# A change to a kernel

A Trainium2 kernel in raw Bass. Each change is traced through the code before it is run; then its result is given, and at the end why.

## The inputs

From the reference program:

~~~python
D_MODEL = 1024
BATCH = 1
SEQ = 256
DEPTH = 2
DEC_BATCH = 8
DEC_SEQ = 4
PAST_LEN = 2048
PAGE_SIZE = 128
CHUNK = 128
N_GROUPS_A = 8
D_A = 1024
GROUP_A = D_A // N_GROUPS_A
D_B = 1024
CONV_W = 3
D_PLE = 256
N_KEYS = 128
N_EXPERTS = N_KEYS * N_KEYS
PEER_HEADS = 8
D_QUERY = 256
D_HALF = D_QUERY // 2
TOPK = 16
PEER_BLOCK = 256
EPS = 1e-6
D_IN = 2 * D_A + 3 * D_B + 2 * D_MODEL
kernel_name = 'hybrid_gmlp_shortconv_peer_decoder_step'
_drawn_inputs = setup_inputs
def setup_inputs(seed: int = 0) -> dict:
    key = jax.random.key(seed)
    ks = jax.random.split(key, 32)
    f32 = jnp.float32
    nrm = lambda k, s, sc: (jax.random.normal(k, s, f32) * sc).astype(f32)
    gain = lambda k, s: 1.0 + 0.02 * jax.random.normal(k, s, f32)
    return {
        'x_prompt': nrm(ks[0], (BATCH, SEQ, D_MODEL), 1.0),
        'x_sample': nrm(ks[1], (DEC_BATCH, DEC_SEQ, D_MODEL), 1.0),
        'state_conv': nrm(ks[2], (DEPTH, DEC_BATCH, CONV_W - 1, D_B), 1.0),
        'p_prompt': nrm(ks[3], (DEPTH, BATCH, SEQ, D_PLE), 1.0),
        'p_sample': nrm(ks[4], (DEPTH, DEC_BATCH, DEC_SEQ, D_PLE), 1.0),
        'ln1': gain(ks[5], (DEPTH, D_MODEL)),
        'w_in': nrm(ks[6], (DEPTH, D_MODEL, D_IN), D_MODEL ** -0.5),
        'ln_v': gain(ks[7], (DEPTH, D_A)),
        'w_s': nrm(ks[8], (DEPTH, N_GROUPS_A, CHUNK, CHUNK), CHUNK ** -0.5),
        'b_s': gain(ks[9], (DEPTH, N_GROUPS_A, CHUNK)),
        'conv_w': nrm(ks[10], (DEPTH, CONV_W, D_B), CONV_W ** -0.5),
        'w_a': nrm(ks[11], (DEPTH, D_A, D_MODEL), D_A ** -0.5),
        'w_b': nrm(ks[12], (DEPTH, D_B, D_MODEL), D_B ** -0.5),
        'w_o': nrm(ks[13], (DEPTH, D_MODEL, D_MODEL), D_MODEL ** -0.5),
        'ln2': gain(ks[14], (DEPTH, D_MODEL)),
        'w_q': nrm(ks[15], (DEPTH, D_MODEL, PEER_HEADS * D_QUERY), D_MODEL ** -0.5),
        'k1': nrm(ks[16], (DEPTH, N_KEYS, D_HALF), D_HALF ** -0.5),
        'k2': nrm(ks[17], (DEPTH, N_KEYS, D_HALF), D_HALF ** -0.5),
        'u_tab': nrm(ks[18], (DEPTH, N_EXPERTS, D_MODEL), D_MODEL ** -0.5),
        'v_tab': nrm(ks[19], (DEPTH, N_EXPERTS, D_MODEL), PEER_HEADS ** -0.5),
        'ln3': gain(ks[20], (DEPTH, D_MODEL)),
        'w_pg': nrm(ks[21], (DEPTH, D_MODEL, D_MODEL), D_MODEL ** -0.5),
        'w_ple': nrm(ks[22], (DEPTH, D_PLE, D_MODEL), D_PLE ** -0.5),
        'ln_f': gain(ks[23], (D_MODEL,)),
    }
def setup_inputs(seed=0):
    import zlib
    import numpy as np
    out = dict(_drawn_inputs(seed))
    spreads = {}
    factors = {'ln3': 19.532, 'ln_f': 8.435}
    for name, (base, spread) in spreads.items():
        noise = np.random.default_rng([zlib.crc32(name.encode()), seed]).standard_normal(out[name].shape)
        drawn = base * np.exp(spread * noise) if base else spread * noise
        out[name] = __import__('jax').numpy.asarray(drawn.astype(out[name].dtype))
    for name, factor in factors.items():
        out[name] = (out[name] * factor).astype(out[name].dtype)
    return out
~~~

## The kernel

This version passes the check below. Parts that the changes do not touch are left out, as marked.

~~~python
import concourse.bass as bass
from concourse import mybir
from contextlib import ExitStack
P = 128
DEPTH = 2
D = 1024
C = D // P
SEQ, DEC_B, DEC_S = 256, 8, 4
DEC = DEC_B * DEC_S
T = SEQ + DEC
CHUNK = 128
GROUPS = 8
HEADS = 8
KEYS = 128
TOPK = 16
D_PLE = 256
CP = D_PLE // P
EPS = 1e-6
TT = 96
NT = T // TT
ROUTES = NT * HEADS
EXT = 2 + SEQ + DEC_B * (2 + DEC_S)
SEGS = ["v", "u", "c", "x", "b", "ga", "gb"]
Q_IN = 0
Q_A = 14
Q_B = 16
Q_O = 18
Q_Q = 20
Q_U = 24
Q_V = Q_U + KEYS // 4
Q_PG = Q_V + KEYS // 4
Q_PLE = Q_PG + 2
QUADS = Q_PLE + 1
UNITS = 4 * QUADS
U_TOP = 12
U_ONLY = 2
U_MIX = KEYS // 4 - U_TOP - U_ONLY
E_MIX = 4 * (U_TOP + U_ONLY)
EVACS = UNITS - KEYS
NORMS = 4
PREPS = 7
F32 = mybir.dt.float32
F32R = mybir.dt.float32r
U32 = mybir.dt.uint32
ALU = mybir.AluOpType
ACT = mybir.ActivationFunctionType
AX = mybir.AxisListType
LOWEST = -3.0e38
def hybrid_trunk(nc, stream, x_in, pe_in, conv_in, gains_in, ws_in, ws_blk_in, bias_in, keys_in,
                 y_out, conv_out, v_out):
    ctx = ExitStack()
    with ctx:
        def sb(name, shape, dt, where=ctx):
            return where.enter_context(nc.sbuf_tensor(name, shape, dt))
        def sem(name):
            return ctx.enter_context(nc.semaphore(name))
        raw = sb("raw", [P, 4, D], F32)
        w_hi = sb("w_hi", [P, 2, D], F32R)
        w_lo = sb("w_lo", [P, 2, D], F32R)
        h_hi = sb("h_hi", [P, C, T], F32R)
        h_lo = sb("h_lo", [P, C, T], F32R)
        gains = sb("gains", [P, DEPTH, 8, C], F32)
        iota = sb("iota", [P, P], F32)
        ident = sb("ident", [P, P], F32)
        ones = sb("ones", [P, P], F32)
        eps = sb("eps", [P, 1], F32)
        routeT = sb("routeT", [P, 3, T], F32)
        hot1 = sb("hot1", [P, 4, P], F32)
        hot2 = sb("hot2", [P, 4, P], F32)
        act_u = sb("act_u", [P, 2, T], F32)
# ... lines 71 to 84 left out
        after = sb("after", [P, C, 2 + 2 * DEC_B], F32, mixer)
        mixer.close()
        routing = ExitStack()
        scores = sb("scores", [TT, ROUTES, 2, KEYS], F32, routing)
        row = sb("row", [TT, 2, KEYS], F32, routing)
        top = sb("top", [TT, TOPK], F32, routing)
        cut = sb("cut", [TT, 2, KEYS], F32, routing)
        cand = sb("cand", [TT, TOPK, TOPK], F32, routing)
        cand2 = sb("cand2", [TT, TOPK, TOPK], F32, routing)
        hit = sb("hit", [TT, 2, TOPK, TOPK], F32, routing)
        best = sb("best", [TT, 2, TOPK], F32, routing)
        besti = sb("besti", [TT, 2, TOPK], U32, routing)
        bestf = sb("bestf", [TT, 2, TOPK], F32, routing)
        pick = sb("pick", [TT, TOPK], U32, routing)
        pick2 = sb("pick2", [TT, 2, TOPK], U32, routing)
        pickf = sb("pickf", [TT, 2, TOPK], F32, routing)
        route = sb("route", [TT, 3, ROUTES, TOPK], F32, routing)
        total = sb("total", [TT, ROUTES], F32, routing)
        keys = sb("keys", [P, 2, KEYS], F32, routing)
        routing.close()
        front.close()
        mat = sb("mat", [P, KEYS, T], F32)
        sq = ext[:, :, 0:T]
        ps = ctx.enter_context(nc.psum_tensor("ps", [P, 8, 512], F32))
        x_keep = nc.dram_tensor("x_keep", (P, C * T), F32, kind="Internal").ap()
        raw_in = [sem(f"raw_in{j}") for j in range(4)]
        hi = sem("hi")
        lo = sem("lo")
        mm = sem("mm")
        evac = sem("evac")
        passed = sem("passed")
# ... lines 116 to 134 left out
        mix_ok = sem("mix_ok")
# ... lines 136 to 140 left out
        s_used = sem("s_used")
# ... lines 142 to 146 left out
        ex_ok = sem("ex_ok")
        rt_w = sem("rt_w")
        rT_ok = sem("rT_ok")
        rT_in = sem("rT_in")
        one_ok = sem("one_ok")
        hot_ok = sem("hot_ok")
        g_ok = sem("g_ok")
        g_used = sem("g_used")
        au_used = sem("au_used")
        m_hi = sem("m_hi")
        m_lo = sem("m_lo")
        block = ctx.enter_context(nc.Block())
        def flat(ap):
            return ap.rearrange("p a b -> p (a b)")
        def sample(ap):
            return ap.rearrange("p c (b s) -> p c b s", b=DEC_B)
        def unit_ap(tensor, k):
            return tensor[:, bass.ds(k, 1), :].rearrange("p o n -> p (o n)")
        @block.sync
        def _(sp):
            quads = stream.rearrange("(q j) p n -> j q p n", j=4)
            for j in range(4):
                sp.dma_start(raw[:, j, :], quads[j, 0]).then_inc(raw_in[j], 16)
            with sp.Fori(1, DEPTH * QUADS) as q:
                free = [sp.snap(q * 4 + (j - 3)) for j in range(4)]
                for j in range(4):
                    src = quads[j][bass.ds(q, 1)].rearrange("o p n -> (o p) n")
                    sp.wait_ge(lo, free[j])
                    sp.dma_start(raw[:, j, :], src).then_inc(raw_in[j], 16)
        @block.gpsimd
        def _(pool):
            pool.dma_start(gains[:, :, :, :], gains_in).then_inc(gains_got, 16)
            pool.dma_start(x[:, :, :], x_in).then_inc(x_got, 16)
            pool.iota(iota[:, :], [[1, P]], base=0, channel_multiplier=0,
                      allow_small_or_imprecise_dtypes=True).then_inc(const_pool, 1)
            pool.wait_ge(const_dve, 3)
            pool.affine_select(ident[:, :], ident[:, :], [[-1, P]], ALU.is_equal, 0.0, base=0,
                               channel_multiplier=1).then_inc(const_pool, 1)
            with pool.Fori(0, DEPTH) as L:
# ... lines 186 to 189 left out
                pool.dma_start(ws[:, :, :], ws_in[bass.ds(L, 1)].rearrange("o p g t -> (o p) g t")
                               ).then_inc(mixw_got, 16)
                pool.dma_start(bias[:, :, :], bias_in[bass.ds(L, 1)]).then_inc(mixw_got, 16)
                pool.dma_start(prev[:, :, :, :].rearrange("p c b s -> p (c b s)"),
                               conv_in[bass.ds(L, 1)].rearrange("o p c b s -> (o p) (c b s)")
# ... lines 195 to 211 left out
                pool.sem_inc(passed, 1)
                pool.dma_start(conv_out[bass.ds(L, 1)].rearrange("o p c s -> (o p) (c s)"),
                               flat(after[:, :, :])).then_inc(out_c, 16)
                pool.wait_ge(s_used, L * GROUPS + GROUPS)
                pool.sem_inc(passed, 1)
                pool.dma_start(keys[:, :, :], keys_in[bass.ds(L, 1)].rearrange("o p h k -> (o p) h k")
                               ).then_inc(keys_got, 16)
                pool.wait_ge(x_new, L * 3 + 2)
                pool.sem_inc(passed, 1)
                pool.dma_start(x_keep, flat(x[:, :, :])).then_inc(kept, 16)
                pool.wait_ge(rT_in, L + 1)
                pool.sem_inc(passed, 1)
                pool.memset(mat[:, E_MIX:KEYS, :], 1.0).then_inc(one_ok, 1)
                pool.wait_ge(m_lo, L * KEYS + KEYS)
                pool.sem_inc(passed, 1)
                pool.dma_start(flat(x[:, :, :]), x_keep).then_inc(back, 16)
                pool.dma_start(z[:, 0:CP, :], pe_in[bass.ds(L, 1)].rearrange("o p c t -> (o p) c t")
                               ).then_inc(pe_got, 16)
# ... lines 230 to 236 left out
        def _(act):
            for _ in range(4):
                act.nop().then_inc(evac, 1)
            act.wait_ge(const_dve, 3)
            act.wait_ge(x_got, 16)
            with act.Fori(0, DEPTH) as L:
                q0 = act.snap(L * QUADS)
                u0 = act.snap(L * UNITS)
                def split(q, j):
                    act.wait_ge(raw_in[j], (q0 + q) * 16 + 16)
                    act.activation(w_hi[:, j % 2, :], raw[:, j, :], ACT.Copy).then_inc(hi, 1)
                def step(q, j, last=False):
                    act.wait_ge(mm, u0 + q * 4 + (j + 1))
                    if not last:
                        split(q + (j + 2) // 4, (j + 2) % 4)
                def segment(q_first, quads, evacuate):
                    with act.Fori(0, quads) as i:
                        for j in range(4):
                            step(i + q_first, j)
                            evacuate(i, j).then_inc(evac, 1)
                def squares(n, src):
                    act.activation(sq, src, ACT.Square).then_inc(sq_ok, 1)
                def mean_root(n):
                    act.wait_ge(ss_ok, L * NORMS + n)
                    act.activation(root[:, :], ps[:, 4, 0:T], ACT.Sqrt, bias=eps[:, 0:1],
                                   scale=1.0 / D).then_inc(rt_ok, 1)
                def upper(dst, src):
                    act.activation(dst, src, ACT.Copy).then_inc(op_hi, 1)
                def to_z(first, func):
                    def evacuate(i, j):
                        return act.activation(unit_ap(z, i * 4 + (first + j)), ps[:, j, 0:T], func)
                    return evacuate
# ... lines 269 to 296 left out
                segment(Q_B, 2, to_z(16, ACT.Copy))
                act.wait_ge(mix_ok, L + 1)
                upper(h_hi[:, :, :], t_op[:, :, :])
                segment(Q_O, 2, to_z(24, ACT.Copy))
# ... lines 301 to 307 left out
                for g in range(ROUTES // 2):
                    act.wait_ge(sc_ok, L * (ROUTES // 2) + (g + 1))
                    act.activation(scores[:, 2 * g:2 * g + 2, :, :].rearrange("p a b k -> p (a b k)"),
                                   ps[0:TT, 4 + g % 4, :], ACT.Copy).then_inc(sc_in, 1)
                def to_mat(i, j):
                    return act.activation(unit_ap(mat, i * 4 + j), ps[:, j, 0:T], ACT.Gelu_apprx_tanh)
                act.wait_ge(kept, L * 16 + 16)
                segment(Q_U, U_TOP, to_mat)
                act.wait_ge(top_ok, L + 1)
                act.activation(route[:, 2, :, :].rearrange("p r k -> p (r k)"),
                               route[:, 2, :, :].rearrange("p r k -> p (r k)"), ACT.Exp).then_inc(ex_ok, 1)
                def to_mat2(i, j):
                    return act.activation(unit_ap(mat, i * 4 + (4 * U_TOP + j)), ps[:, j, 0:T],
                                          ACT.Gelu_apprx_tanh)
                segment(Q_U + U_TOP, U_ONLY, to_mat2)
                with act.Fori(0, U_MIX) as i:
                    for j in range(4):
                        step(i + (Q_U + U_TOP + U_ONLY), j)
                        act.wait_ge(au_used, L * (4 * U_MIX) + i * 4 + (j + 1))
                        act.activation(act_u[:, j % 2, :], ps[:, j, 0:T], ACT.Gelu_apprx_tanh).then_inc(evac, 1)
                def mat_upper(e, j):
                    act.activation(h_hi[:, j, :], unit_ap(mat, e), ACT.Copy).then_inc(m_hi, 1)
                act.wait_ge(au_used, L * (4 * U_MIX) + (4 * U_MIX + 2))
                act.wait_ge(g_used, L * (T // 4) + (T // 4 + 2))
                mat_upper(0, 0)
                mat_upper(1, 1)
                with act.Fori(0, KEYS // 4 - 1) as i:
# ... lines 335 to 349 left out
                for j in range(4):
                    step(Q_PLE, j, last=(j >= 2))
                    for k in range(2):
                        a = act.activation(z[:, 16 + 2 * j + k, :], ps[:, (2 * j + k) % 4, 0:T], ACT.Copy)
                    a.then_inc(evac, 1)
            act.wait_ge(x_new, DEPTH * 3 + 1)
            act.activation(sq, x[:, :, :], ACT.Square).then_inc(sq_ok, 1)
            act.wait_ge(ss_ok, DEPTH * NORMS + 1)
            act.activation(root[:, :], ps[:, 4, 0:T], ACT.Sqrt, bias=eps[:, 0:1], scale=1.0 / D).then_inc(rt_ok, 1)
        @block.vector
        def _(dve):
            dve.memset(ones[:, :], 1.0).then_inc(const_dve, 1)
            dve.memset(ident[:, :], 1.0).then_inc(const_dve, 1)
            dve.memset(eps[:, :], EPS).then_inc(const_dve, 1)
            for _ in range(2):
# ... lines 365 to 370 left out
            def norm(gain_of, n, src):
                dve.wait_ge(rt_ok, n)
                dve.reciprocal(root[:, :], root[:, :])
                dve.drain()
                for c in range(C):
                    t = dve.scalar_tensor_tensor(out=t_op[:, c, :], in0=src[:, c, :], scalar=gain_of(c),
                                                 in1=root[:, :], op0=ALU.mult, op1=ALU.mult)
                t.then_inc(nt_ok, 1)
                dve.drain()
            with dve.Fori(0, DEPTH) as L:
                u0 = dve.snap(L * UNITS)
                def split(q, j):
                    dve.wait_ge(hi, u0 + q * 4 + (j + 1))
                    dve.tensor_tensor(w_lo[:, j % 2, :], raw[:, j, :], w_hi[:, j % 2, :].bitcast(F32),
                                      ALU.subtract).then_inc(lo, 1)
                def ahead(q, j):
                    split(q + (j + 2) // 4, (j + 2) % 4)
                def segment(q_first, quads):
                    dve.sem_inc(passed, 1)
                    with dve.Fori(0, quads) as i:
                        for j in range(4):
                            ahead(i + q_first, j)
                def gain(kind):
                    return lambda c: gains[:, bass.ds(L, 1), kind, c:c + 1].rearrange("p o c -> p (o c)")
                def evacuated(quads):
                    dve.wait_ge(evac, L * EVACS + (4 + 4 * quads))
                def lower(n, dst, src, upper_half):
                    dve.wait_ge(op_hi, L * PREPS + n)
                    dve.tensor_tensor(dst, src, upper_half.bitcast(F32), ALU.subtract).then_inc(op_lo, 1)
# ... lines 400 to 425 left out
                N = EXT - 2
# ... lines 427 to 438 left out
                dve.tensor_tensor(sample(z[:, 32:40, SEQ:T]), sample(z[:, 32:40, SEQ:T]),
                                  sample(tap[:, :, 2 + SEQ:EXT])[:, :, :, 0:DEC_S], ALU.mult).then_inc(ab_ok, 1)
                dve.drain()
                segment(11, 3)
# ... lines 443 to 451 left out
                dve.wait_ge(out_v, L * 16 + 16)
                dve.tensor_tensor(t_op[:, :, :], z[:, 0:8, :], z[:, 16:24, :], ALU.add).then_inc(mix_ok, 1)
                lower(4, h_lo[:, :, :], t_op[:, :, :], h_hi[:, :, :])
                segment(Q_O, 2)
                evacuated(Q_O + 2)
                dve.tensor_tensor(x[:, :, :], x[:, :, :], z[:, 24:32, :], ALU.add).then_inc(x_new, 1)
                dve.drain()
                norm(gain(2), L * NORMS + 3, x)
                lower(5, h_lo[:, :, :], t_op[:, :, :], h_hi[:, :, :])
                segment(Q_Q, 4)
                def top16(dst, idx, src, spare):
                    dve.max(dst[:, 0:8], src)
                    dve.drain()
                    dve.max_index(idx[:, 0:8], dst[:, 0:8], src)
                    dve.match_replace(spare, dst[:, 0:8], src, LOWEST)
                    dve.drain()
                    dve.max(dst[:, 8:16], spare)
                    dve.drain()
                    dve.max_index(idx[:, 8:16], dst[:, 8:16], spare)
                def choose(r):
                    dve.tensor_copy(row[:, :, :], scores[:, bass.ds(r, 1), :, :].rearrange("p o h k -> p (o h) k"))
                    dve.drain()
                    for half in range(2):
                        top16(best[:, half, :], besti[:, half, :], row[:, half, :], cut[:, half, :])
                    dve.drain()
                    dve.tensor_copy(bestf[:, :, :], besti[:, :, :])
                    dve.tensor_tensor(cand[:, :, :], best[:, 0, :].unsqueeze(2).to_broadcast([TT, TOPK, TOPK]),
                                      best[:, 1, :].unsqueeze(1).to_broadcast([TT, TOPK, TOPK]), ALU.add)
                    dve.drain()
                    top16(top[:, :], pick[:, :], flat(cand[:, :, :]), flat(cand2[:, :, :]))
                    dve.drain()
                    dve.tensor_scalar(pick2[:, 0, :], pick[:, :], 4, None, ALU.logical_shift_right)
                    dve.tensor_scalar(pick2[:, 1, :], pick[:, :], 15, None, ALU.bitwise_and)
                    dve.drain()
                    dve.tensor_copy(pickf[:, :, :], pick2[:, :, :])
                    dve.drain()
                    for half in range(2):
                        dve.tensor_tensor(hit[:, half, :, :],
                                          pickf[:, half, :].unsqueeze(2).to_broadcast([TT, TOPK, TOPK]),
                                          iota[0:TT, 0:TOPK].unsqueeze(1).to_broadcast([TT, TOPK, TOPK]), ALU.is_equal)
                    dve.drain()
                    for half in range(2):
                        dve.tensor_tensor(hit[:, half, :, :], hit[:, half, :, :],
                                          bestf[:, half, :].unsqueeze(1).to_broadcast([TT, TOPK, TOPK]), ALU.mult)
                    dve.drain()
                    dve.tensor_reduce(route[:, 0:2, bass.ds(r, 1), :].rearrange("p h o k -> p h (o k)"),
                                      hit[:, :, :, :], AX.X, ALU.add)
                    dve.tensor_scalar(route[:, 2, bass.ds(r, 1), :].rearrange("p o k -> p (o k)"), top[:, :],
                                      top[:, 0:1], None, ALU.subtract)
                dve.wait_ge(sc_in, L * (ROUTES // 2) + ROUTES // 2)
                dve.sem_inc(passed, 1)
                with dve.Fori(0, U_TOP) as i:
                    for j in range(4):
                        ahead(i + Q_U, j)
                        if j % 2 == 1:
                            choose(i * 2 + j // 2)
                dve.drain().then_inc(top_ok, 1)
                segment(Q_U + U_TOP, 1)
                dve.wait_ge(ex_ok, L + 1)
                dve.tensor_reduce(total[:, :], route[:, 2, :, :], AX.X, ALU.add)
                dve.drain()
                dve.reciprocal(total[:, :], total[:, :])
                dve.drain()
                dve.tensor_tensor(route[:, 2, :, :], route[:, 2, :, :],
                                  total[:, :].unsqueeze(2).to_broadcast([TT, ROUTES, TOPK]), ALU.mult)
                dve.drain().then_inc(rt_w, 1)
                segment(Q_U + U_TOP + 1, U_ONLY - 1)
                dve.wait_ge(rT_ok, L + 1)
                for k in range(3):
                    dve.tensor_copy(routeT[:, k, :], ps[:, 4 + k, 0:T])
                dve.drain().then_inc(rT_in, 1)
                def one_hots(g):
                    for k in range(4):
                        def col(a):
                            return routeT[:, a, bass.ds(g * 4 + k, 1)]
                        dve.tensor_scalar(hot1[:, k, :], iota[:, :], col(0), col(2), ALU.is_equal, ALU.mult)
                        dve.tensor_scalar(hot2[:, k, :], iota[:, :], col(1), None, ALU.is_equal)
                    dve.drain().then_inc(hot_ok, 1)
                dve.wait_ge(one_ok, L + 1)
                dve.sem_inc(passed, 1)
                with dve.Fori(0, U_MIX) as i:
                    for j in range(4):
                        g = i * 4 + j
                        one_hots(g)
                        ahead(i + (Q_U + U_TOP + U_ONLY), j)
                        dve.wait_ge(evac, L * EVACS + g + (4 * (Q_U + U_TOP + U_ONLY) + 5))
                        tile = unit_ap(mat, i * 4 + (E_MIX + j))
                        dve.tensor_tensor(tile, tile, act_u[:, j % 2, :], ALU.mult).then_inc(au_used, 1)
                        dve.drain()
                        dve.wait_ge(g_ok, L * (T // 4) + g + 1)
                        part = mat[:, :, bass.ds(g * 4, 4)]
                        dve.tensor_tensor(part, part, ps[:, 4 + j % 2, :].rearrange("p (k e) -> p e k", k=4),
                                          ALU.mult).then_inc(g_used, 1)
                        dve.drain()
                def mat_lower(e, j):
                    dve.wait_ge(m_hi, L * KEYS + e + 1)
                    dve.tensor_tensor(h_lo[:, j, :], unit_ap(mat, e), h_hi[:, j, :].bitcast(F32),
                                      ALU.subtract).then_inc(m_lo, 1)
                mat_lower(0, 0)
                mat_lower(1, 1)
                with dve.Fori(0, KEYS // 4 - 1) as i:
                    for j in range(4):
                        ahead(i + Q_V, j)
                        mat_lower(i * 4 + (j + 2), (j + 2) % 4)
                for j in range(4):
                    ahead(Q_PG - 1, j)
                    if j < 2:
                        mat_lower(KEYS - 2 + j, j + 2)
                dve.wait_ge(mm, u0 + 4 * Q_PG)
                dve.wait_ge(back, L * 16 + 16)
                for c in range(C):
# ... lines 563 to 572 left out
                dve.drain()
                dve.tensor_tensor(x[:, :, :], x[:, :, :], z[:, 16:24, :], ALU.add).then_inc(x_new, 1)
                dve.drain()
            norm(lambda c: gains[:, 0, 7, c:c + 1], DEPTH * NORMS + 1, x)
        @block.tensor
        def _(pe):
            pe.wait_ge(const_dve, 3)
            pe.wait_ge(const_pool, 2)
            def sum_squares(n):
                pe.wait_ge(sq_ok, n)
                for c in range(C):
                    m = pe.matmul(ps[:, 4, 0:T], ones[:, :], sq[:, c, :], start=(c == 0), stop=(c == C - 1))
                m.then_inc(ss_ok, 1)
            with pe.Fori(0, DEPTH) as L:
                u0 = pe.snap(L * UNITS)
                e0 = pe.snap(L * EVACS)
                def product(out, w, j, col, rhs_hi, rhs_lo, first, last):
                    wh = w_hi[:, j % 2, col:col + P]
                    wl = w_lo[:, j % 2, col:col + P]
                    pe.matmul(out, wh, rhs_hi, start=first, stop=False)
                    pe.matmul(out, wh, rhs_lo, start=False, stop=False)
                    return pe.matmul(out, wl, rhs_hi, start=False, stop=last)
                def unit(q, j, evac_q, a_hi, a_lo):
                    pe.wait_ge(lo, u0 + q * 4 + (j + 1))
                    pe.wait_ge(evac, e0 + evac_q * 4 + (j + 1))
                    for c in range(C):
                        m = product(ps[:, j, 0:T], None, j, c * P, a_hi[:, c, :], a_lo[:, c, :], c == 0, c == C - 1)
                    m.then_inc(mm, 1)
                def segment(q_first, quads, a_hi=h_hi, a_lo=h_lo, skipped=0):
                    pe.sem_inc(passed, 1)
                    with pe.Fori(0, quads) as i:
                        for j in range(4):
                            unit(i + q_first, j, i + (q_first - skipped), a_hi, a_lo)
                def operand(n):
                    pe.wait_ge(op_lo, L * PREPS + n)
# ... lines 608 to 624 left out
                for g in range(GROUPS):
                    if g >= 4:
                        pe.wait_ge(s_used, L * GROUPS + (g - 3))
                    out = ps[:, 4 + g % 4, 0:T]
                    pe.matmul(out, ones[0:1, :], bias[0:1, g, :], start=True, stop=False)
# ... lines 630 to 632 left out
                    pe.matmul(out[:, SEQ:T], v_tok[0:DEC, 2, g * P:g * P + P], ws_blk[:, g, :],
                              start=False, stop=True).then_inc(s_ok, 1)
                segment(8, 6)
                operand(2)
# ... lines 637 to 644 left out
                pe.wait_ge(keys_got, L * 16 + 16)
                pe.wait_ge(evac, e0 + (4 + 4 * (Q_Q + 4)))
                for r in range(ROUTES):
                    g, tile, head = r // 2, r // HEADS, r % HEADS
                    if r % 2 == 0 and g >= 4:
                        pe.wait_ge(sc_in, L * (ROUTES // 2) + (g - 3))
                    for half in range(2):
                        at = r % 2 * 2 * KEYS + half * KEYS
# ... lines 653 to 659 left out
                for k in range(3):
                    for tile in range(NT):
                        m = pe.transpose(ps[:, 4 + k, tile * TT:tile * TT + TT],
                                         route[:, k, tile * HEADS:tile * HEADS + HEADS, :].rearrange(
                                             "p r k -> p (r k)"), ident[0:TT, 0:TT])
                m.then_inc(rT_ok, 1)
                with pe.Fori(0, U_MIX) as i:
                    for j in range(4):
                        q = i + (Q_U + U_TOP + U_ONLY)
                        unit(q, j, q, h_hi, h_lo)
                        pe.wait_ge(hot_ok, L * (T // 4) + i * 4 + (j + 1))
                        pe.wait_ge(g_used, L * (T // 4) + i * 4 + (j + 1))
                        for k in range(4):
                            m = pe.matmul(ps[:, 4 + j % 2, k * P:k * P + P], hot2[:, k, :], hot1[:, k, :],
                                          start=True, stop=True)
                        m.then_inc(g_ok, 1)
                def expert_unit(q, j, e, first=False, last=False):
                    pe.wait_ge(lo, u0 + q * 4 + (j + 1))
                    pe.wait_ge(m_lo, L * KEYS + e + 1)
                    for c in range(C):
                        m = product(ps[:, c, 0:T], None, j, c * P, h_hi[:, j, :], h_lo[:, j, :], first, last)
                    m.then_inc(mm, 1)
                for j in range(4):
                    expert_unit(Q_V, j, j, first=(j == 0))
# ... lines 684 to 692 left out
                for j in range(4):
                    pe.wait_ge(lo, u0 + (4 * Q_PLE + j + 1))
                    pe.wait_ge(evac, e0 + (4 * (Q_PLE - KEYS // 4) + j + 3))
                    for k in range(2):
                        for c in range(CP):
                            m = product(ps[:, (2 * j + k) % 4, 0:T], None, j, (k * CP + c) * P,
                                        b_hi[:, c, :], b_lo[:, c, :], c == 0, c == CP - 1)
                    m.then_inc(mm, 1)
            sum_squares(DEPTH * NORMS + 1)
def kernel(x_prompt, x_sample, state_conv, p_prompt, p_sample, ln1, w_in, ln_v, w_s, b_s, conv_w, w_a, w_b,
# ... lines 703 to 706 left out
    def lay(a):
        return np.ascontiguousarray(np.asarray(a))
    def tiles(w):
        w = np.asarray(w)
        k, n = w.shape
        return w.reshape(k // P, P, n // P, P).transpose(2, 1, 0, 3).reshape(n // P, P, k)
# ... lines 713 to 732 left out
    def tokens(prompt, sample):
        f = prompt.shape[-1]
        a = np.concatenate([np.asarray(prompt).reshape(SEQ, f), np.asarray(sample).reshape(DEC, f)])
        return lay(a.T.reshape(f // P, P, T).transpose(1, 0, 2))
    def per_feature(a):
        return np.asarray(a).reshape(C, P).T
# ... lines 739 to 745 left out
    keys = np.stack([np.asarray(k1).transpose(0, 2, 1), np.asarray(k2).transpose(0, 2, 1)], axis=2)
# ... lines 747 to 759 left out
    ins = [nc.dram_tensor(n, a.shape, F32, kind="ExternalInput").ap() for n, a in arrays.items()]
    shapes = {"y_out": (P, C, T), "conv_out": (DEPTH, P, C, 2 + 2 * DEC_B),
              "v_out": (DEPTH, P, C, DEC)}
    outs = [nc.dram_tensor(n, sh, F32, kind="ExternalOutput").ap() for n, sh in shapes.items()]
# ... lines 764 to 766 left out
    after = got["conv_out"]
# ... lines 768 to 772 left out
~~~

## The check

Each version is built for the chip and then run in the instruction-level simulator with its race detector on. The run must end, and the outputs must be finite and agree with the reference within bounds. A version can fail by a data race, a semaphore race, a deadlock, NaN or inf, wrong values, a read of memory that it has not written, or a refusal by the build. The simulator fills memory that was never written with NaN and refuses most reads of bytes that still belong to an earlier tile. The race detector takes semaphore waits and drains, with what follows from them, as order. Queue order serves between TensorE's matmuls and transposes, except in the row-tile case below; on another engine it does not order a compute instruction's write after an earlier compute instruction's read, whatever the distance. It also counts as data races, when nothing orders them, two engines on one PSUM bank and 32-partition quadrant, reads included; two matmuls from different row tiles of one tiling mode into one bank and quadrant; and two Pool instructions in which different Q7 cores both read or both write the same 16 partitions, the cores being counted from each operand's start partition. A wait on an engine's compute instruction covers its earlier compute instructions. Most reads of SBUF or PSUM bytes last written under another tensor's name are refused, padding included.

## Change 1, to the kernel above

~~~diff
--- before.py
+++ after.py
@@ -32,9 +32,12 @@
 Q_PLE = Q_PG + 2
 QUADS = Q_PLE + 1
 UNITS = 4 * QUADS
-U_TOP = 12
-U_ONLY = 2
-U_MIX = KEYS // 4 - U_TOP - U_ONLY
+U_MIX = 12
+GROUP = 4
+N_GROUPS = T // GROUP
+PER_QUAD = N_GROUPS // U_MIX
+U_ONLY = 3
+U_TOP = KEYS // 4 - U_ONLY - U_MIX
 E_MIX = 4 * (U_TOP + U_ONLY)
 EVACS = UNITS - KEYS
 NORMS = 4
@@ -86,25 +89,25 @@
         mixer.close()
         routing = ExitStack()
         scores = sb("scores", [TT, ROUTES, 2, KEYS], F32, routing)
-        row = sb("row", [TT, 2, KEYS], F32, routing)
-        top = sb("top", [TT, TOPK], F32, routing)
-        cut = sb("cut", [TT, 2, KEYS], F32, routing)
-        cand = sb("cand", [TT, TOPK, TOPK], F32, routing)
-        cand2 = sb("cand2", [TT, TOPK, TOPK], F32, routing)
-        hit = sb("hit", [TT, 2, TOPK, TOPK], F32, routing)
-        best = sb("best", [TT, 2, TOPK], F32, routing)
-        besti = sb("besti", [TT, 2, TOPK], U32, routing)
-        bestf = sb("bestf", [TT, 2, TOPK], F32, routing)
-        pick = sb("pick", [TT, TOPK], U32, routing)
-        pick2 = sb("pick2", [TT, 2, TOPK], U32, routing)
-        pickf = sb("pickf", [TT, 2, TOPK], F32, routing)
+        row = sb("row", [TT, 4, KEYS], F32, routing)
+        best = sb("best", [TT, 4, TOPK], F32, routing)
+        besti = sb("besti", [TT, 4, TOPK], U32, routing)
+        bestf = sb("bestf", [TT, 4, TOPK], F32, routing)
+        hit = sb("hit", [TT, 4, TOPK, TOPK], F32, routing)
+        top = sb("top", [TT, 2, TOPK], F32, routing)
+        pick = sb("pick", [TT, 2, TOPK], U32, routing)
+        pick2 = sb("pick2", [TT, 4, TOPK], U32, routing)
+        pickf = sb("pickf", [TT, 4, TOPK], F32, routing)
         route = sb("route", [TT, 3, ROUTES, TOPK], F32, routing)
         total = sb("total", [TT, ROUTES], F32, routing)
-        keys = sb("keys", [P, 2, KEYS], F32, routing)
         routing.close()
         front.close()
         mat = sb("mat", [P, KEYS, T], F32)
         sq = ext[:, :, 0:T]
+        keys = z[:, 5 * C, 0:2 * KEYS].rearrange("p (h k) -> p h k", h=2)
+        cut = hit[:, 0:2, :, :].rearrange("p r (h a) b -> p (r h) (a b)", h=2)
+        cand = hit[:, 2:4, :, :]
+        cand2 = row[:, :, :].rearrange("p (r h) (a b) -> p r (h a) b", r=2, b=TOPK)
         ps = ctx.enter_context(nc.psum_tensor("ps", [P, 8, 512], F32))
         x_keep = nc.dram_tensor("x_keep", (P, C * T), F32, kind="Internal").ap()
         raw_in = [sem(f"raw_in{j}") for j in range(4)]
@@ -148,7 +151,6 @@
         rt_w = sem("rt_w")
         rT_ok = sem("rT_ok")
         rT_in = sem("rT_in")
-        one_ok = sem("one_ok")
         hot_ok = sem("hot_ok")
         g_ok = sem("g_ok")
         g_used = sem("g_used")
@@ -212,16 +214,22 @@
                 pool.sem_inc(passed, 1)
                 pool.dma_start(conv_out[bass.ds(L, 1)].rearrange("o p c s -> (o p) (c s)"),
                                flat(after[:, :, :])).then_inc(out_c, 16)
-                pool.wait_ge(s_used, L * GROUPS + GROUPS)
+                pool.wait_ge(mix_ok, L + 1)
                 pool.sem_inc(passed, 1)
                 pool.dma_start(keys[:, :, :], keys_in[bass.ds(L, 1)].rearrange("o p h k -> (o p) h k")
                                ).then_inc(keys_got, 16)
                 pool.wait_ge(x_new, L * 3 + 2)
                 pool.sem_inc(passed, 1)
                 pool.dma_start(x_keep, flat(x[:, :, :])).then_inc(kept, 16)
-                pool.wait_ge(rT_in, L + 1)
+                pool.wait_ge(lo, L * UNITS + 4 * Q_U + 2)
                 pool.sem_inc(passed, 1)
-                pool.memset(mat[:, E_MIX:KEYS, :], 1.0).then_inc(one_ok, 1)
+                with pool.Fori(Q_U, Q_V) as q:
+                    for j in range(4):
+                        n = q * 4 + (j + 2)
+                        pool.wait_ge(hi, L * UNITS + n + 1)
+                        pool.sem_inc(passed, 1)
+                        pool.tensor_tensor(w_lo[:, j % 2, :], raw[:, (j + 2) % 4, :],
+                                           w_hi[:, j % 2, :].bitcast(F32), ALU.subtract).then_inc(lo, 1)
                 pool.wait_ge(m_lo, L * KEYS + KEYS)
                 pool.sem_inc(passed, 1)
                 pool.dma_start(flat(x[:, :, :]), x_keep).then_inc(back, 16)
@@ -314,8 +322,7 @@
                 act.wait_ge(kept, L * 16 + 16)
                 segment(Q_U, U_TOP, to_mat)
                 act.wait_ge(top_ok, L + 1)
-                act.activation(route[:, 2, :, :].rearrange("p r k -> p (r k)"),
-                               route[:, 2, :, :].rearrange("p r k -> p (r k)"), ACT.Exp).then_inc(ex_ok, 1)
+                act.activation(route[:, 2, :, :], route[:, 2, :, :], ACT.Exp).then_inc(ex_ok, 1)
                 def to_mat2(i, j):
                     return act.activation(unit_ap(mat, i * 4 + (4 * U_TOP + j)), ps[:, j, 0:T],
                                           ACT.Gelu_apprx_tanh)
@@ -328,7 +335,7 @@
                 def mat_upper(e, j):
                     act.activation(h_hi[:, j, :], unit_ap(mat, e), ACT.Copy).then_inc(m_hi, 1)
                 act.wait_ge(au_used, L * (4 * U_MIX) + (4 * U_MIX + 2))
-                act.wait_ge(g_used, L * (T // 4) + (T // 4 + 2))
+                act.wait_ge(g_used, L * N_GROUPS + (N_GROUPS + 2))
                 mat_upper(0, 0)
                 mat_upper(1, 1)
                 with act.Fori(0, KEYS // 4 - 1) as i:
@@ -459,54 +466,60 @@
                 norm(gain(2), L * NORMS + 3, x)
                 lower(5, h_lo[:, :, :], t_op[:, :, :], h_hi[:, :, :])
                 segment(Q_Q, 4)
-                def top16(dst, idx, src, spare):
-                    dve.max(dst[:, 0:8], src)
-                    dve.drain()
-                    dve.max_index(idx[:, 0:8], dst[:, 0:8], src)
-                    dve.match_replace(spare, dst[:, 0:8], src, LOWEST)
-                    dve.drain()
-                    dve.max(dst[:, 8:16], spare)
-                    dve.drain()
-                    dve.max_index(idx[:, 8:16], dst[:, 8:16], spare)
-                def choose(r):
-                    dve.tensor_copy(row[:, :, :], scores[:, bass.ds(r, 1), :, :].rearrange("p o h k -> p (o h) k"))
-                    dve.drain()
-                    for half in range(2):
-                        top16(best[:, half, :], besti[:, half, :], row[:, half, :], cut[:, half, :])
-                    dve.drain()
+                def top16(pairs):
+                    for dst, idx, src, spare in pairs:
+                        dve.max(dst[:, 0:8], src)
+                    dve.drain()
+                    for dst, idx, src, spare in pairs:
+                        dve.match_replace(spare, dst[:, 0:8], src, LOWEST)
+                        dve.max_index(idx[:, 0:8], dst[:, 0:8], src)
+                    dve.drain()
+                    for dst, idx, src, spare in pairs:
+                        dve.max(dst[:, 8:16], spare)
+                    dve.drain()
+                    for dst, idx, src, spare in pairs:
+                        dve.max_index(idx[:, 8:16], dst[:, 8:16], spare)
+                    dve.drain()
+                def choose(pair):
+                    grid = [TT, 2, TOPK, TOPK]
+                    dve.tensor_copy(row[:, :, :].rearrange("p h k -> p (h k)"),
+                                    scores[:, bass.ds(pair * 2, 2), :, :].rearrange("p r h k -> p (r h k)"))
+                    dve.drain()
+                    top16([(best[:, h, :], besti[:, h, :], row[:, h, :], cut[:, h, :]) for h in range(4)])
                     dve.tensor_copy(bestf[:, :, :], besti[:, :, :])
-                    dve.tensor_tensor(cand[:, :, :], best[:, 0, :].unsqueeze(2).to_broadcast([TT, TOPK, TOPK]),
-                                      best[:, 1, :].unsqueeze(1).to_broadcast([TT, TOPK, TOPK]), ALU.add)
-                    dve.drain()
-                    top16(top[:, :], pick[:, :], flat(cand[:, :, :]), flat(cand2[:, :, :]))
-                    dve.drain()
-                    dve.tensor_scalar(pick2[:, 0, :], pick[:, :], 4, None, ALU.logical_shift_right)
-                    dve.tensor_scalar(pick2[:, 1, :], pick[:, :], 15, None, ALU.bitwise_and)
+                    by_route = best[:, :, :].rearrange("p (r h) k -> p r h k", h=2)
+                    dve.tensor_tensor(cand[:, :, :, :], by_route[:, :, 0, :].unsqueeze(3).to_broadcast(grid),
+                                      by_route[:, :, 1, :].unsqueeze(2).to_broadcast(grid), ALU.add)
+                    dve.drain()
+                    top16([(top[:, r, :], pick[:, r, :], flat(cand[:, r, :, :]), flat(cand2[:, r, :, :]))
+                           for r in range(2)])
+                    ranks = pick2[:, :, :].rearrange("p (r h) k -> p r h k", h=2)
+                    dve.tensor_scalar(ranks[:, :, 0, :], pick[:, :, :], 4, None, ALU.logical_shift_right)
+                    dve.tensor_scalar(ranks[:, :, 1, :], pick[:, :, :], 15, None, ALU.bitwise_and)
                     dve.drain()
                     dve.tensor_copy(pickf[:, :, :], pick2[:, :, :])
-                    dve.drain()
-                    for half in range(2):
-                        dve.tensor_tensor(hit[:, half, :, :],
-                                          pickf[:, half, :].unsqueeze(2).to_broadcast([TT, TOPK, TOPK]),
-                                          iota[0:TT, 0:TOPK].unsqueeze(1).to_broadcast([TT, TOPK, TOPK]), ALU.is_equal)
-                    dve.drain()
-                    for half in range(2):
-                        dve.tensor_tensor(hit[:, half, :, :], hit[:, half, :, :],
-                                          bestf[:, half, :].unsqueeze(1).to_broadcast([TT, TOPK, TOPK]), ALU.mult)
-                    dve.drain()
-                    dve.tensor_reduce(route[:, 0:2, bass.ds(r, 1), :].rearrange("p h o k -> p h (o k)"),
-                                      hit[:, :, :, :], AX.X, ALU.add)
-                    dve.tensor_scalar(route[:, 2, bass.ds(r, 1), :].rearrange("p o k -> p (o k)"), top[:, :],
-                                      top[:, 0:1], None, ALU.subtract)
+                    for r in range(2):
+                        dve.tensor_scalar(route[:, 2, bass.ds(pair * 2 + r, 1), :].rearrange("p o k -> p (o k)"),
+                                          top[:, r, :], top[:, r, 0:1], None, ALU.subtract)
+                    dve.drain()
+                    grid = [TT, 4, TOPK, TOPK]
+                    dve.tensor_tensor(hit[:, :, :, :], pickf[:, :, :].unsqueeze(3).to_broadcast(grid),
+                                      iota[0:TT, 0:TOPK].unsqueeze(1).unsqueeze(1).to_broadcast(grid),
+                                      ALU.is_equal)
+                    dve.drain()
+                    dve.tensor_tensor(hit[:, :, :, :], hit[:, :, :, :],
+                                      bestf[:, :, :].unsqueeze(2).to_broadcast(grid), ALU.mult)
+                    dve.drain()
+                    for r in range(2):
+                        dve.tensor_reduce(route[:, 0:2, bass.ds(pair * 2 + r, 1), :].rearrange(
+                            "p h o k -> p h (o k)"), hit[:, 2 * r:2 * r + 2, :, :], AX.X, ALU.add)
                 dve.wait_ge(sc_in, L * (ROUTES // 2) + ROUTES // 2)
                 dve.sem_inc(passed, 1)
-                with dve.Fori(0, U_TOP) as i:
-                    for j in range(4):
-                        ahead(i + Q_U, j)
-                        if j % 2 == 1:
-                            choose(i * 2 + j // 2)
+                with dve.Fori(0, ROUTES // 2) as pair:
+                    choose(pair)
                 dve.drain().then_inc(top_ok, 1)
-                segment(Q_U + U_TOP, 1)
+                before = KEYS - -(-4 * (3 * TOPK + 1) * ROUTES // (4 * T)) - 1
+                dve.memset(mat[:, E_MIX:before, :], 1.0)
                 dve.wait_ge(ex_ok, L + 1)
                 dve.tensor_reduce(total[:, :], route[:, 2, :, :], AX.X, ALU.add)
                 dve.drain()
@@ -515,40 +528,52 @@
                 dve.tensor_tensor(route[:, 2, :, :], route[:, 2, :, :],
                                   total[:, :].unsqueeze(2).to_broadcast([TT, ROUTES, TOPK]), ALU.mult)
                 dve.drain().then_inc(rt_w, 1)
-                segment(Q_U + U_TOP + 1, U_ONLY - 1)
                 dve.wait_ge(rT_ok, L + 1)
                 for k in range(3):
                     dve.tensor_copy(routeT[:, k, :], ps[:, 4 + k, 0:T])
                 dve.drain().then_inc(rT_in, 1)
                 def one_hots(g):
-                    for k in range(4):
-                        def col(a):
-                            return routeT[:, a, bass.ds(g * 4 + k, 1)]
-                        dve.tensor_scalar(hot1[:, k, :], iota[:, :], col(0), col(2), ALU.is_equal, ALU.mult)
-                        dve.tensor_scalar(hot2[:, k, :], iota[:, :], col(1), None, ALU.is_equal)
-                    dve.drain().then_inc(hot_ok, 1)
-                dve.wait_ge(one_ok, L + 1)
-                dve.sem_inc(passed, 1)
-                with dve.Fori(0, U_MIX) as i:
-                    for j in range(4):
-                        g = i * 4 + j
-                        one_hots(g)
-                        ahead(i + (Q_U + U_TOP + U_ONLY), j)
-                        dve.wait_ge(evac, L * EVACS + g + (4 * (Q_U + U_TOP + U_ONLY) + 5))
-                        tile = unit_ap(mat, i * 4 + (E_MIX + j))
-                        dve.tensor_tensor(tile, tile, act_u[:, j % 2, :], ALU.mult).then_inc(au_used, 1)
-                        dve.drain()
-                        dve.wait_ge(g_ok, L * (T // 4) + g + 1)
-                        part = mat[:, :, bass.ds(g * 4, 4)]
-                        dve.tensor_tensor(part, part, ps[:, 4 + j % 2, :].rearrange("p (k e) -> p e k", k=4),
+                    for k in range(GROUP):
+                        dve.tensor_scalar(hot1[:, k, :], iota[:, :], routeT[:, 0, bass.ds(g * GROUP + k, 1)],
+                                          routeT[:, 2, bass.ds(g * GROUP + k, 1)], ALU.is_equal, ALU.mult)
+                    grid = [P, GROUP, P]
+                    dve.tensor_tensor(hot2[:, :, :], iota[:, :].unsqueeze(1).to_broadcast(grid),
+                                      routeT[:, 1, bass.ds(g * GROUP, GROUP)].unsqueeze(2).to_broadcast(grid),
+                                      ALU.is_equal).then_inc(hot_ok, 1)
+                def spread(i, last=False):
+                    tile_after = {1: 0, 3: 1, 4: 2, 5: 3}
+                    tiles = 0
+                    for k in range(PER_QUAD):
+                        g = i * PER_QUAD + k
+                        dve.wait_ge(g_ok, L * N_GROUPS + g + 1)
+                        if not (last and k == PER_QUAD - 1):
+                            one_hots(g + 1)
+                        dve.wait_ge(au_used, L * (4 * U_MIX) + i * 4 + (tiles + 2))
+                        part = mat[:, :, bass.ds(g * GROUP, GROUP)]
+                        dve.tensor_tensor(part, part, ps[:, 4 + k % 2, :].rearrange("p (k e) -> p e k", k=GROUP),
                                           ALU.mult).then_inc(g_used, 1)
-                        dve.drain()
+                        if k in tile_after:
+                            j = tile_after[k]
+                            dve.wait_ge(evac, L * EVACS + i * 4 + (4 * (Q_U + U_TOP + U_ONLY) + 5 + j))
+                            dve.wait_ge(g_used, L * N_GROUPS + g + 3)
+                            tile = unit_ap(mat, i * 4 + (E_MIX + j))
+                            dve.tensor_tensor(tile, tile, act_u[:, j % 2, :], ALU.mult).then_inc(au_used, 1)
+                            tiles += 1
+                dve.memset(mat[:, before:KEYS, :], 1.0)
+                one_hots(0)
+                dve.drain()
+                with dve.Fori(0, U_MIX - 1) as i:
+                    spread(i)
+                spread(U_MIX - 1, last=True)
+                dve.drain()
                 def mat_lower(e, j):
                     dve.wait_ge(m_hi, L * KEYS + e + 1)
                     dve.tensor_tensor(h_lo[:, j, :], unit_ap(mat, e), h_hi[:, j, :].bitcast(F32),
                                       ALU.subtract).then_inc(m_lo, 1)
                 mat_lower(0, 0)
                 mat_lower(1, 1)
+                dve.wait_ge(lo, u0 + 4 * Q_V + 2)
+                dve.sem_inc(passed, 1)
                 with dve.Fori(0, KEYS // 4 - 1) as i:
                     for j in range(4):
                         ahead(i + Q_V, j)
@@ -586,7 +611,7 @@
             with pe.Fori(0, DEPTH) as L:
                 u0 = pe.snap(L * UNITS)
                 e0 = pe.snap(L * EVACS)
-                def product(out, w, j, col, rhs_hi, rhs_lo, first, last):
+                def product(out, j, col, rhs_hi, rhs_lo, first, last):
                     wh = w_hi[:, j % 2, col:col + P]
                     wl = w_lo[:, j % 2, col:col + P]
                     pe.matmul(out, wh, rhs_hi, start=first, stop=False)
@@ -596,7 +621,7 @@
                     pe.wait_ge(lo, u0 + q * 4 + (j + 1))
                     pe.wait_ge(evac, e0 + evac_q * 4 + (j + 1))
                     for c in range(C):
-                        m = product(ps[:, j, 0:T], None, j, c * P, a_hi[:, c, :], a_lo[:, c, :], c == 0, c == C - 1)
+                        m = product(ps[:, j, 0:T], j, c * P, a_hi[:, c, :], a_lo[:, c, :], c == 0, c == C - 1)
                     m.then_inc(mm, 1)
                 def segment(q_first, quads, a_hi=h_hi, a_lo=h_lo, skipped=0):
                     pe.sem_inc(passed, 1)
@@ -660,24 +685,33 @@
                 for k in range(3):
                     for tile in range(NT):
                         m = pe.transpose(ps[:, 4 + k, tile * TT:tile * TT + TT],
-                                         route[:, k, tile * HEADS:tile * HEADS + HEADS, :].rearrange(
-                                             "p r k -> p (r k)"), ident[0:TT, 0:TT])
+                                         route[:, k, tile * HEADS:tile * HEADS + HEADS, :].rearrange("p r k -> p (r k)"),
+                                         ident[0:TT, 0:TT])
                 m.then_inc(rT_ok, 1)
                 with pe.Fori(0, U_MIX) as i:
+                    groups_at = [5, 10, 16, 21, 26, 31]
+                    done, k = 0, 0
                     for j in range(4):
-                        q = i + (Q_U + U_TOP + U_ONLY)
-                        unit(q, j, q, h_hi, h_lo)
-                        pe.wait_ge(hot_ok, L * (T // 4) + i * 4 + (j + 1))
-                        pe.wait_ge(g_used, L * (T // 4) + i * 4 + (j + 1))
-                        for k in range(4):
-                            m = pe.matmul(ps[:, 4 + j % 2, k * P:k * P + P], hot2[:, k, :], hot1[:, k, :],
-                                          start=True, stop=True)
-                        m.then_inc(g_ok, 1)
+                        pe.wait_ge(lo, u0 + i * 4 + (4 * (Q_U + U_TOP + U_ONLY) + j + 1))
+                        pe.wait_ge(evac, e0 + i * 4 + (4 * (Q_U + U_TOP + U_ONLY) + j + 1))
+                        for c in range(C):
+                            m = product(ps[:, j, 0:T], j, c * P, h_hi[:, c, :], h_lo[:, c, :], c == 0, c == C - 1)
+                            if c == C - 1:
+                                m.then_inc(mm, 1)
+                            done += 1
+                            if done in groups_at:
+                                pe.wait_ge(hot_ok, L * N_GROUPS + i * PER_QUAD + (k + 1))
+                                pe.wait_ge(g_used, L * N_GROUPS + i * PER_QUAD + (k + 1))
+                                for t in range(GROUP):
+                                    m = pe.matmul(ps[:, 4 + k % 2, t * P:t * P + P], hot2[:, t, :], hot1[:, t, :],
+                                                  start=True, stop=True)
+                                m.then_inc(g_ok, 1)
+                                k += 1
                 def expert_unit(q, j, e, first=False, last=False):
                     pe.wait_ge(lo, u0 + q * 4 + (j + 1))
                     pe.wait_ge(m_lo, L * KEYS + e + 1)
                     for c in range(C):
-                        m = product(ps[:, c, 0:T], None, j, c * P, h_hi[:, j, :], h_lo[:, j, :], first, last)
+                        m = product(ps[:, c, 0:T], j, c * P, h_hi[:, j, :], h_lo[:, j, :], first, last)
                     m.then_inc(mm, 1)
                 for j in range(4):
                     expert_unit(Q_V, j, j, first=(j == 0))
@@ -695,7 +729,7 @@
                     pe.wait_ge(evac, e0 + (4 * (Q_PLE - KEYS // 4) + j + 3))
                     for k in range(2):
                         for c in range(CP):
-                            m = product(ps[:, (2 * j + k) % 4, 0:T], None, j, (k * CP + c) * P,
+                            m = product(ps[:, (2 * j + k) % 4, 0:T], j, (k * CP + c) * P,
                                         b_hi[:, c, :], b_lo[:, c, :], c == 0, c == CP - 1)
                     m.then_inc(mm, 1)
             sum_squares(DEPTH * NORMS + 1)
~~~

### Trace

**Step 1, the hunks.**
- Constants: `U_MIX = 12`, `GROUP = 4`, `N_GROUPS = 72`, `PER_QUAD = 6`, `U_ONLY = 3`, `U_TOP = 17`, so `E_MIX = 80`.
- Buffers: the routing tensors are resized for two routes. `keys` becomes a view of `z[:, 40]`, `cut` and `cand` views of `hit`, `cand2` a view of `row`.
- `one_ok` is removed.
- Pool: the keys load waits on `mix_ok`. The memset of `mat` goes, and Pool makes `w_lo` for units `4*Q_U+2` to `4*Q_V+1`, incrementing `lo`.
- ACT: Exp gets a plain 3-D pattern, and one `g_used` wait is written with `N_GROUPS`, its value unchanged.
- DVE: `choose(pair)`, two memsets of `mat`, new `one_hots`, new `spread`, and a hand-over wait on `lo`.
- PE: `product` loses an argument, and six groups are placed per mix quad at `done` = 5, 10, 16, 21, 26, 31.

**Step 2, space.** The old routing tensors take 37216 bytes. The new ones take 24576 + 2048 + 768 + 4096 + 256 + 512 + 4608 + 96 = 36960. The printed change shrinks the sum by 256 bytes, so the build has no new space trouble.

**Step 3, `keys` in `z[:, 40]`.** 256 of 288 columns are used. `mix_ok` is on the DVE addition of `z[:, 0:8]` and `z[:, 16:24]`, which follows the earlier gating on DVE. PE waits on `keys_got`. The bytes keep the name `z`. Which `z` units the queries take is left out, so nothing is concluded from that.

**Step 4, who owns `lo`.** DVE's last split before Q_U is in `segment(Q_Q, 4)`, which ends at unit `4*Q_U+1`, count `4*Q_U+2`. Pool waits for exactly that. Its first n is `4*Q_U+2` and its last is `(Q_V-1)*4+5 = 4*Q_V+1`, count `4*Q_V+2`. DVE waits `u0 + 4 * Q_V + 2` and starts at the next unit. Could two increments meet one wait? The owners are separated by waits, so no. The raw slot is `(j+2)%4` and the w slot `j%2`, as ACT's split uses. `w_lo` reuse is ordered by mm, then ACT's split, then `hi`. Pool touches SBUF only, which is legal.

**Step 5, `choose`.** ROUTES = 24, so 12 pairs. `cut` is [TT, 4, 128] over `hit[0:2]`, `cand` is `hit[2:4]`, and `cand2` over `row` is [TT, 2, 16, 16]. Row reads end in a drain before `cand2` is written. Cut reads end in `top16`'s final drain before the full `hit` write. The next pair writes `cut` only after two drains past `tensor_reduce`. The index algebra holds: rank1*16 + rank2, then shift and mask, with `(r h)` order on both sides. The three free dimensions match what `sample(...)` already feeds to `tensor_tensor`. No fault here.

**Step 6, memset bounds.** `route` plus `total` is 49*24*4 = 4704 bytes; one `mat` unit is 1152 bytes, so 5 units and `before = 122`. The first memset covers units 80 to 121 while `route` is still live. Whether `route` starts beyond unit 122 depends on the front tensors, whose lines are left out. The second memset follows the `rT_ok` wait, after PE's reads of `route`.

**Step 7, counters in the mix.** `hot_ok`: one plus 71 gives 72 per layer. PE group g needs `g_used >= g+1`, which with the initial two means part g-2 is done; banks 4 and 5 alternate and 6 is even. `one_hots(g+1)` overwrites the hot buffers after `g_ok` of g, so PE has read them. Can it hang? Tile 0 comes after group 1 at done=10, unit 0 being finished at 8. Tile 1 is after 21 (16), tile 2 after 26 (24). Tile 3 needs done=32, which PE reaches without DVE. ACT's unit 2 needs tile 0. Nothing circular.

**Step 8, `part` against ACT's writes of `mat`.** `part = mat[:, :, bass.ds(g * GROUP, GROUP)]` reads and writes every unit 0 to 127. Units 68 to 79 come from ACT's `to_mat2`. Formerly the DVE waited on `evac` for the first mix unit before its first `part`, which covered all of these. Now the first `part` at i=0, k=0 is preceded only by `g_ok >= 1` and `au_used >= 2`. The latter is met by the initial count and orders nothing with ACT's recent work. What does `g_ok` carry?

Let n = 4*(Q_U+20), the first mix unit. Group 0 sits at done=5, inside unit n, whose PE waits are `lo >= n+1` and `evac >= n+1`.
- `evac`: four initial nops, so n-3 real evacuations, units up to n-4 (`mat` unit 76).
- `lo` n+1 comes from Pool after `hi` n+1, ACT's split of unit n. ACT issues that in `step` for unit n-2, before `evacuate(i, j)` of unit n-2. It therefore covers ACT up to the evacuation of n-3 (`mat` unit 77).

Evacuations of n-2 and n-1, which write `mat[:, 78, :]` and `mat[:, 79, :]`, are covered by neither.

**Step 9, other routes to that order.** `ex_ok` precedes `to_mat2` in ACT's program. `rT_ok` is PE's: its transposes need `rt_w`, and PE's own earlier matmuls do not imply that ACT has emptied their banks. The PE lines just before the transposes are partly left out; in the printed lines no `evac` wait stands there. `hot_ok` is DVE's own. The DVE drains cover DVE only. The first evac wait in `spread` is at k=1, after parts 0 and 1. So ACT's Gelu writes of columns 0 to 3 in units 78 and 79 are unordered with DVE's read and write of the same bytes in part 0. Part 1 follows group 1 at done=10, in unit n+1, whose `lo` wait covers unit 78 but not 79.

**Step 10, the rest.** In a middle trip i=6, units 0 to 79 have long been covered by evac waits, and tiles are fenced against parts by the self waits `tiles + 2` and `g + 3`. In the last trip `last=True` skips `one_hots(72)`, and ACT's `N_GROUPS + 2` wait matches. The drain before `mat_lower` stands.

**Step 11, weighing.** The data race of step 8 exists in the first mix trip of each layer, independent of timing for a detector that goes by waits. The Trainium skill ("Trainium Architecture — The Big Picture") says engines run in parallel and that unsynchronised access to the same memory is a hazard. Wrong values would need an unlucky schedule; the unordered pair is there on every one. The remaining doubt is a hidden PE wait or the placement of `route`. The forecast is a data race between ACT's last `to_mat2` writes and DVE's first `part`.

Verdict before the run: it fails with a data race (chance of passing: 22 in 100).

### Result

The version failed with a data race.

~~~text
RaceCondition: Single-core race (core 0)
READ(mat) without proper synchronization with prior op WRITE(mat) which is Activation instruction #382, but this READ is only synchronized with Activation instructions through #381.
Prior Instruction I-1479 : ACT Activation out=[dt.float32@mat_set:R[Activation_tmp_1477][[36864, 128], [1, 288]]] in=[dt.float32@ps_set+1024:[[4096, 128], [1, 288]], 0, 1, 0] func=ActivationFunctionType.Gelu_apprx_tanh  update:S[evac]++1
Current Instruction I-2907 : DVE TensorTensor out=[dt.float32@mat_set:R[DVE_tmp_2912][[36864, 128], [288, 128], [1, 4]]] in=[dt.float32@mat_set:R[DVE_tmp_2912][[36864, 128], [288, 128], [1, 4]], dt.float32@ps_set+2048:[[4096, 128], [1, 128], [128, 4]]] op=AluOpType.mult  update:S[g_used]++1
~~~

## Trying a fix

Step 8 found this fault. The prior write, I-1479, ACT #382, fits the last Gelu evacuation into `mat[:, 79, :]`; the current I-2907 is `part` in DVE's `spread`, whose order reaches only #381. DVE must wait for the last `to_mat2` evacuation, once per layer, before the mix.

~~~diff
--- before.py
+++ after.py
@@ -560,4 +560,5 @@
                             dve.tensor_tensor(tile, tile, act_u[:, j % 2, :], ALU.mult).then_inc(au_used, 1)
                             tiles += 1
+                evacuated(Q_U + U_TOP + U_ONLY)
                 dve.memset(mat[:, before:KEYS, :], 1.0)
                 one_hots(0)
~~~

`evacuated` waits for four initial counts plus every unit before the first mix unit, so `mat` units 78 and 79 are written before any `part`. Those evacuations need only `top_ok` from DVE, given earlier, and Pool's `lo`, so no cycle arises. The first tile wait asks for one count more, which agrees. No space changes. A fault that this race hid, at the hand-over of `lo` or in the second layer, is the remaining risk. Chance of passing: 82 in 100.

The patched version passed the check.

The run confirms that the added `evacuated` wait orders every `to_mat2` write before the first `part`; the patched version was not run on a chip. The first try placed the reported write in `mat[:, 79, :]`, but `ps_set+1024` is bank 2, so `j` is 2 and the unit is 78. The patch cures the fault. It gives up the overlap of ACT's last evacuations with the second memset and `one_hots(0)`, which need no such wait.

## Why change 1 failed

The rule comes from the stated check: a DVE read of `mat` needs a wait that covers ACT's write.

A chip can be harmed (not run). The Trainium skill's architecture page calls unsynchronised access to the same memory a real hazard. ACT's evacuation of unit 79 stands behind a split that waits for `raw_in`, so a slow DMA can delay it past `part`. The late Gelu write then erases the product.

The trace in hindsight. Step 8 decided the case and holds: the run's boundary between covered and uncovered ACT instructions is the one it drew. Recounted and correct: 37216 and 36960 bytes, `before = 122`, 72 groups, and the groups at 5, 10, 16, 21, 26, 31.

Steps 3, 6 and 9 left doubts on left-out lines. The race report rules out a hidden PE wait that would order the pair. The patched version's pass shows that the check found no fault in the `keys` view or in where `route` lies against the first memset. The trace named no second fault.

To carry over. When a restructured loop moves an access ahead of the wait that used to precede it, follow each remaining wait back to the last instruction it covers on the writing engine. If that engine issues look-ahead work before its write, a semaphore from the look-ahead does not cover the write.
